# A change to a kernel

A Trainium2 kernel in raw Bass. Each change is traced through the code before it is run; then its result is given, and at the end why.

## The inputs

From the reference program:

~~~python
D_MODEL = 2048
BATCH = 1
SEQ = 256
DEPTH = 1
DEC_BATCH = 8
DEC_SEQ = 1
PAST_LEN = 2048
PAGE_SIZE = 128
F32 = jnp.float32
HEAD_DIM = 128
RET_HEADS = D_MODEL // (2 * HEAD_DIM)
NSA_HEADS = D_MODEL // (2 * HEAD_DIM)
NSA_KV_HEADS = 2
RET_W = RET_HEADS * HEAD_DIM
NSA_W = NSA_HEADS * HEAD_DIM
KV_W = NSA_KV_HEADS * HEAD_DIM
MIX_W = RET_W + NSA_W
RET_CHUNK = 128
RET_ROPE_THETA = 10000.0
ROPE_THETA = 500000.0
ROT_DIM = HEAD_DIM // 4
CMP_BLOCK = 64
SEL_TOPK = 16
WINDOW = 512
WIN_Q_BLOCK = 128
SEL_Q_BLOCK = 64
N_GROUPS = 4
EXPERTS_PER_GROUP = 8
N_EXPERTS = N_GROUPS * EXPERTS_PER_GROUP
EXPERT_TOPK = 2
D_EXPERT = 512
MOE_BLOCK = 128
LN_EPS = 1e-5
GN_EPS = 1e-5
NEG = -1e30
DEEPNORM_ALPHA = (2 * DEPTH) ** 0.25
DEEPNORM_BETA = (8 * DEPTH) ** -0.25
SPLITS = (RET_W, RET_W, RET_W, RET_W, NSA_W, KV_W, KV_W, KV_W, KV_W, KV_W, KV_W, NSA_HEADS * 3)
IN_W = sum(SPLITS)
kernel_name = 'retnet_nsa_hymba_hmoe_deepnorm_step'
~~~

The reference program's inputs, by name, type and shape:

~~~text
x_prompt: float32 [1, 256, 2048]
x_sample: float32 [8, 1, 2048]
cache_cmp_k: float32 [1, 160, 128, 2, 128]
cache_cmp_v: float32 [1, 160, 128, 2, 128]
cache_sel_k: float32 [1, 160, 128, 2, 128]
cache_sel_v: float32 [1, 160, 128, 2, 128]
cache_win_k: float32 [1, 8, 512, 2, 128]
cache_win_v: float32 [1, 8, 512, 2, 128]
state_ret: float32 [1, 8, 8, 128, 128]
page_table: int32 [8, 16]
w_in: float32 [1, 2048, 6680]
w_cmp_k: float32 [1, 64, 128]
w_cmp_v: float32 [1, 64, 128]
ret_gn_g: float32 [1, 1024]
w_o: float32 [1, 2048, 2048]
ln1_g: float32 [1, 2048]
ln1_b: float32 [1, 2048]
w_group: float32 [1, 2048, 4]
b_group: float32 [1, 4]
w_expert: float32 [1, 2048, 32]
b_expert: float32 [1, 32]
w_gate: float32 [1, 32, 2048, 512]
w_up: float32 [1, 32, 2048, 512]
w_down: float32 [1, 32, 512, 2048]
ln2_g: float32 [1, 2048]
ln2_b: float32 [1, 2048]
~~~

## The kernel

This version passes the check below. Parts that the changes do not touch are left out, as marked.

~~~python
from contextlib import ExitStack
import numpy as np
import concourse.bass as bass
from concourse import mybir
F32 = mybir.dt.float32
I32 = mybir.dt.int32
ALU = mybir.AluOpType
F32R = mybir.dt.float32r
ACT = mybir.ActivationFunctionType
AX_X = mybir.AxisListType.X
P = 128
D = 2048
KT = D // P
NP_TOK, NS_TOK = 256, 8
T = NP_TOK + NS_TOK
TOK = ((0, 128), (128, 128), (256, 8))
DH = 128
H = 8
KV = 2
# ... lines 20 to 24 left out
CHUNK = 512
# ... lines 26 to 30 left out
NG, EPG, NE, DE = 4, 8, 32, 512
BS = 64
NOVER = 2 * T // BS
NB = NE + NOVER
FAR = 65536.0
SCALE = DH ** -0.5
ALPHA = 2.0 ** 0.25
# ... lines 38 to 53 left out
def constants():
# ... lines 55 to 61 left out
    (cr, sr), (cn, sn) = _rope_table(places, DH, 10000.0), _rope_table(places, DH // 4, 500000.0)
    twice = lambda t: np.concatenate([t.T, t.T], 0)
    crossed = np.concatenate([sr.T, -sr.T], 0)
    half = np.arange(16)
# ... lines 66 to 80 left out
    last = slot == BS - 1
# ... lines 82 to 98 left out
    row = np.arange(64)
# ... lines 100 to 114 left out
class Counter:
    def __init__(self, eng, sem):
        self.eng, self.sem, self.base, self.k, self.i, self.per = eng, sem, 0, 0, None, 0
    def enter(self, i, per):
        self.base, self.k, self.i, self.per = self.base + self.k, 0, i, per
    def leave(self, turns):
        assert self.k == self.per, (self.k, self.per)
        self.base, self.k, self.i = self.base + self.per * turns, 0, None
    def value(self):
        return self.base + self.k if self.i is None else self.i * self.per + (self.base + self.k)
    def link(self, ins):
        ins.then_inc(self.sem, 1)
        self.k += 1
        self.eng.wait_ge(self.sem, self.value())
class Memory:
    pass
def view(base, first, *dims):
    v = base[:, first:first + int(np.prod(dims))]
    if len(dims) == 1:
        return v
    names = "abcd"[:len(dims)]
    return v.rearrange(f"p ({' '.join(names)}) -> p {' '.join(names)}", **dict(zip(names, dims)))
class Taker:
    def __init__(self, base, first, end):
        self.base, self.at, self.end = base, first, end
    def __call__(self, *dims):
        v = view(self.base, self.at, *dims)
        self.at += int(np.prod(dims))
        assert self.at <= self.end, (self.at, self.end)
        return v
RING, PROJ = 0, 20480
WORK = PROJ + 2 * IN_W
KVC = WORK + 7168
CONST = KVC + 1024
MISC = CONST + 3200
XT0 = 47816
END = XT0 + KT * T
KEEP = 850
SLOT = 4 * CHUNK
# ... lines 154 to 160 stand in the diff
    c + 2 * DH * r for r in range(4) for c in (RQ, RK, RV, RG))
N_TILES = 2 * len(GROUP_COLS)
Q_TILE, R_TILE = 12, 20
FRONT_SLOTS = 6
G_Q, G_RQ, G_RK, G_KV5, G_KVW, G_RV, G_RG = range(7)
N_WIN = 6
def phase_f(nc, a, o, m, sem):
    arena, ps, ft, cst = m.arena, m.ps, m.xt, m.cst
    _, CP = constants()[0]
    c_ = lambda n, r=P: cst[0:r, CP[n][0]:CP[n][0] + CP[n][1]]
    ident = c_("ident")
    take = Taker(arena, 0, KVC)
    ring = take(FRONT_SLOTS, KT, DH)
    x = take(KT, T)
    gath, wsl = take(16, KV * DH), take(16, DH)
    wrep = take(2, DH)
    w_gl, gl_sb = take(KT, 32), take(T)
    tok = take(6, 2, KV * DH)
    cw = take(2, 2, KV * DH)
    kt, ck_t, v_t = take(2, KV, T), take(KV, T), take(2, NP_TOK)
# ... lines 181 to 184 left out
    mx, nm, sm, rc = (take(2, 2, 3) for _ in range(4))
# ... lines 186 to 193 left out
    stats, agg, rstd = take(2, 2, 6), take(2, 2, 2), take(2, 2)
    gn_t = take(H)
    page_of, half_of, gather_row, eighth = (take(n).bitcast(I32) for n in (2, 8, 8, NS_TOK))
    s_t, rows = m.s_t, m.rows
# ... lines 198 to 203 left out
    S = {n: sem(n) for n in names.split()}
# ... lines 205 to 214 left out
    with nc.Block() as block:
        @block.sync
        def _(sp):
            for part in (0, 1):
                sp.dma_start(x[:, 8 * part:8 * part + 8, :],
                             a["x_t"].rearrange("p (k t) -> p k t", k=KT)[:, 8 * part:8 * part + 8, :]).then_inc(loaded[part], 16)
            for n in range(N_TILES):
                if n >= FRONT_SLOTS:
                    sp.wait_ge(S["tile_done"], n - FRONT_SLOTS + 1)
                col = GROUP_COLS[n // 2] + DH * (n % 2)
                sp.dma_start(ring[:, n % FRONT_SLOTS], w_in[:, :, col:col + DH]).then_inc(w_full[n % FRONT_SLOTS], 16)
            sp.wait_ge(S["gath_free"], 17)
            sp.wait_ge(S["wsl_free"], 9)
# ... lines 228 to 230 left out
        def _(pool):
            pool.memset(zero, 0.0).then_inc(S["zero_ready"], 1)
            pool.memset(w_gl, 0.0).then_inc(S["zero_ready"], 1)
            for g in (0, 1):
                src = a["page_table"][4 * g:4 * g + 4, :].rearrange("s n -> (s n)").unsqueeze(1).unsqueeze(2)
                pool.dma_start(page_of[:, g:g + 1], src.broadcast_to([64, 2, 1])).then_inc(S["rows_in"], 16)
# ... lines 237 to 243 left out
            for kind in (0, 1):
                for quarter in range(4):
                    pool.wait_ge(S["wsl_free"], 4 * kind + quarter + 1)
                    pool.dma_start(wsl, a[("w_cmp_k", "w_cmp_v")[kind]][quarter * 16:quarter * 16 + 16, :]
                                   .unsqueeze(0).broadcast_to([P, 16, DH])).then_inc(S["wsl_in"], 16)
# ... lines 249 to 264 left out
        def _(act):
# ... lines 266 to 268 left out
            act.dma_start(w_gl[:, :, 0:NGL], a["w_gl"].rearrange("p (k n) -> p k n", k=KT)).then_inc(S["gl_in"], 16)
# ... lines 270 to 277 left out
            def tok_out(p):
                act.wait_ge(S["k_tok"], p + 1)
                A.copy(tok[:, p], ps[:, 2 + p % 2, :].rearrange("p (t c) -> p t c", t=2)).then_inc(S["tok_in"], 1)
# ... lines 281 to 284 left out
            def take_tile(n):
                act.wait_ge(S["tile_done"], n + 1)
                bank = ps[:, n % 2, 0:T]
                if n < 4:
                    A.copy(kt[:, n // 2, n % 2], bank).then_inc(S["a_free"], 1)
                elif n < 6:
                    A.copy(ck_t[:, n % 2], bank).then_inc(S["a_free"], 1)
                elif n < Q_TILE:
# ... lines 293 to 295 left out
                    A.copy(v_t[:, n % 2], bank[:, 0:NP_TOK]).then_inc(S["a_free"], 1)
                elif n < R_TILE:
# ... lines 298 to 300 left out
                    A.copy(q_t[:, i % 3], bank).then_inc(S["a_free"], 1)
                else:
                    r, j = (n - R_TILE) // 8, (n - R_TILE) % 8
                    h = 2 * r + j % 2
                    if j in (4, 5):
# ... lines 306 to 308 left out
                        A.copy(rv_t[:, j % 2], bank[:, 0:NP_TOK]).then_inc(S["a_free"], 1)
                    elif j in (6, 7):
# ... lines 311 to 313 left out
                        A.activation(rg_t[:, j % 2], bank[:, 0:NP_TOK], ACT.Silu).then_inc(S["a_free"], 1)
# ... lines 315 to 323 left out
            def retained(h):
# ... lines 325 to 327 left out
                A.activation(k_dec[:, u], ps[:, 2 + u, 256:512].rearrange("p (t d) -> p t d", t=2), ACT.Copy,
                             scale=c_("k_dec")[:, h:h + 1]).then_inc(S["r_kv"], 1)
            for n in range(N_TILES + 3):
# ... lines 331 to 336 left out
                if n == 10:
                    act.wait_ge(S["c4_ready"], 1)
                    A.copy(kc4, ps[:, 4, 0:8].rearrange("p (k b) -> p k b", k=KV))
                    A.copy(vc4[0:4, :], ps[0:4, 4, 256:512]).then_inc(S["c4_in"], 1)
                if n == 12:
                    act.wait_ge(S["gl_done"], 1)
                    A.copy(gl_sb, ps[:, 4, 0:T]).then_inc(S["gl_ev"], 1)
                if n == 13:
                    act.wait_ge(S["gl_fold"], 1)
                    A.activation(gates, ps[:, 5, 0:64].rearrange("p (t c) -> p t c", t=2)[:, :, 0:NGL], ACT.Sigmoid)
                    A.activation(gate_s[0:NS_TOK], ps[0:NS_TOK, 5, 64:64 + NGL], ACT.Sigmoid).then_inc(S["gates_in"], 1)
                    act.wait_ge(S["gates_in"], 1)
                    act.dma_start(m.ps_g, gate_s[0:NS_TOK]).then_inc(S["gate_out"], 16)
# ... lines 350 to 353 left out
                if Q_TILE + 3 <= n < R_TILE + 3:
                    act.wait_ge(S["n_pt"], n - Q_TILE - 2)
                    A.copy(prob_t[:, 0:512], ps[:, 4, :]).then_inc(S["a_pt"], 1)
# ... lines 357 to 362 left out
                if Q_TILE + 3 <= n < R_TILE + 3:
                    i = n - Q_TILE - 3
                    act.wait_ge(S["n_o"], i + 1)
                    A.copy(ft[:, H + i, 0:NP_TOK], ps[:, 7, 0:NP_TOK]).then_inc(S["n_out"], 1)
                if n >= R_TILE + 6:
                    r, j = (n - R_TILE) // 8, (n - R_TILE) % 8
                    if j in (6, 7):
                        h = 2 * r + j - 6
                        act.wait_ge(S["r_var"], h + 1)
                        A.activation(rstd[:, h % 2], agg[:, h % 2, :, 1], ACT.Sqrt, bias=c_("eps")).then_inc(S["r_std"], 1)
            act.wait_ge(S["s_rows"], 1)
            A.copy(rows[0:64, 0:3, :], ps[0:64, 2, 0:384].rearrange("p (g d) -> p g d", g=3))
            A.copy(rows[0:32, 3, :], ps[0:32, 2, 384:512]).then_inc(S["s_rows_in"], 1)
            act.wait_ge(S["s_rows_in"], 1)
            act.dma_start(m.ps_v.rearrange("s (h d) -> (s h) d", d=DH), rows[0:64, 0, :]).then_inc(S["s_kept"], 16)
            act.dma_start(m.kv5_d.rearrange("s x d -> (s x) d"), rows[0:64, 2, :]).then_inc(S["s_kept"], 16)
            act.dma_start(m.kvw_d.rearrange("s x d -> (s x) d"), rows[0:32, 3, :]).then_inc(S["s_kept"], 16)
# ... lines 380 to 388 left out
        def _(v):
# ... lines 390 to 398 left out
            def rope_full(n):
# ... lines 400 to 404 left out
                bank = ps[:, n % 2, 0:T]
# ... lines 406 to 408 left out
                v.sem_inc(S["v_free"], 1)
                v.tensor_tensor(by_head(G_RK if is_k else G_RQ)[:, h], r_tmp[0][:, NP_TOK:T], r_tmp[1][:, NP_TOK:T], ALU.add)
                done.link(v.tensor_tensor(out[:, 0:NP_TOK], r_tmp[0][:, 0:NP_TOK], r_tmp[1][:, 0:NP_TOK], ALU.add))
                v.sem_inc(S["r_k" if is_k else "r_q"], 1)
# ... lines 413 to 425 left out
            def shares(i):
# ... lines 427 to 438 left out
                v.sem_inc(S["n_prob"], 1)
            def masked(h):
                v.wait_ge(S["r_tr"], h + 1)
                v.tensor_tensor(att[:, h % 2], ps[:, 4 + h % 2, 0:256].rearrange("p (c i) -> p c i", c=2),
                                c_("dmask")[:, h * P:(h + 1) * P].unsqueeze(1).broadcast_to([P, 2, P]), ALU.mult).then_inc(S["r_attd"], 1)
# ... lines 444 to 448 left out
            def normed(h):
                u = h % 2
                v.wait_ge(S["r_o"], h + 1)
                bank = ps[:, 4 + u]
# ... lines 453 to 457 left out
                v.bn_aggr(agg[:, u, 1], stats[:, u, 1]).then_inc(S["r_var"], 1)
# ... lines 459 to 461 left out
                v.tensor_scalar(o_n[:, u, 1], o1[:, u], agg[:, u, 1, 0:1], rstd[:, u, 1:2], ALU.subtract, ALU.mult).then_inc(S["r_on"], 1)
# ... lines 463 to 467 left out
            def pool_step(n):
# ... lines 469 to 477 left out
                v.sem_inc(S["gath_free"], 1)
                if g:
                    v.sem_inc(S["wsl_free"], 1)
            v.wait_ge(S["rows_in"], 16 * (4 + NS_TOK))
# ... lines 482 to 486 left out
            v.sem_inc(S["wsl_free"], 1)
            v.sem_inc(S["gath_free"], 1)
# ... lines 489 to 540 left out
        def _(pe):
            def half(n, part):
# ... lines 543 to 738 left out
def phase_s(nc, a, o, m, sem):
    arena, ps, xt, ident, tr = m.arena, m.ps, m.xt, m.cst[:, 0:P], m.s_t
    (_, CP), (_, CS), _ = constants()
# ... lines 742 to 757 left out
    stats, agg, std = w(6), w(2), w(1)
# ... lines 759 to 773 left out
    S = {n: sem(n) for n in names.split()}
# ... lines 775 to 777 left out
    with nc.Block() as block:
        @block.sync
        def _(sp):
# ... lines 781 to 801 left out
            for b in (6, 7):
                sp.wait_ge(S["s_vst"], b - 5)
                window_in(sp, a, m, NS_TOK + b)
            for n in range(3):
                sp.wait_ge(st_out[n], 16 * len(range(n, NS_TOK, 3)))
        @block.gpsimd
        def _(pool):
# ... lines 809 to 820 left out
        def _(act):
# ... lines 822 to 830 left out
            A.copy(kct.rearrange("p a b -> p (a b)"), ps[:, 1, :]).then_inc(S["s_kct_in"], 1)
            def exps(h):
                act.wait_ge(S["s_nm"], h + 1)
                A.activation(prob[:, h, :], prob[:, h, :], ACT.Exp, bias=nm[:, h, 0:1], accum_out=sums[:, h, 0:1])
                A.activation(probw[:, h, :], probw[:, h, :], ACT.Exp, bias=nm[:, h, 1:2], accum_out=sums[:, h, 1:2]).then_inc(S["s_exp"], 1)
            def turned_probs(h):
                act.wait_ge(S["s_pt"], h + 1)
                A.copy(pt[:, h], ps[:, h, :].rearrange("p (j r) -> p j r", j=4)).then_inc(S["s_pt_a"], 1)
            def keep_out(q):
                act.wait_ge(S["s_vst"], 2 * q + 2)
                A.copy(outs[:, 2 * q:2 * q + 2, :], ps[:, 4 + q, :].rearrange("p (b d) -> p b d", b=2)).then_inc(S["s_out_a"], 1)
            for i in range(2 * NS_TOK):
                if i >= 2:
                    act.wait_ge(S["s_scored"], i - 1)
                for c in range(5):
                    n = 5 * i + c
                    act.wait_ge(S["s_turned"], n + 1)
                    A.copy(keys_t[:, i % 2, c], ps[:, 5 + n % 3, :]).then_inc(S["s_keys"], 1)
                if i == 2:
                    act.wait_ge(S["s_cmax"], 1)
                    A.activation(prob_c[0:64, :], prob_c[0:64, :], ACT.Exp, bias=cn[0:64], accum_out=csum[0:64]).then_inc(S["s_cexp"], 1)
# ... lines 852 to 858 left out
            A.activation(std[0:64, :], agg[0:64, 1:2], ACT.Sqrt, bias=m.cst[0:64, CP["eps"][0]:CP["eps"][0] + 1]).then_inc(S["s_std"], 1)
            turned_probs(1)
            act.wait_ge(S["s_ft"], 1)
            A.copy(xt[:, 0:H, NP_TOK:T], ps[:, 2, 256:320].rearrange("p (s h) -> p h s", h=H)).then_inc(S["s_ftin"], 1)
            keep_out(2)
            act.wait_ge(S["s_ot"], 1)
            A.copy(xt[:, H:2 * H, NP_TOK:T], ps[:, 0, 0:64].rearrange("p (s h) -> p h s", h=H)).then_inc(S["s_fin"], 1)
# ... lines 866 to 868 left out
        def _(v):
# ... lines 870 to 975 left out
            v.bn_aggr(agg[0:64, :], stats[0:64, :]).then_inc(S["s_var"], 1)
# ... lines 977 to 985 left out
        def _(pe):
            id64 = ident[0:64, 0:64]
            def turns(i):
                b, kv = i // 2, i % 2
                for c in range(5):
# ... lines 991 to 997 left out
                    for j in range(4):
                        rows = pages[b % 4][:, 4 * c + j, :] if c < 4 else windows[:, b % N_WIN, j * KV * DH:(j + 1) * KV * DH]
# ... lines 1000 to 1018 left out
            def turn_peaks(h):
# ... lines 1020 to 1022 left out
                pe.transpose(ps[0:2, 3, 0:P], mx[:, h, :], ident).then_inc(S["s_mxt"], 1)
            def turn_back(h):
# ... lines 1025 to 1027 left out
                pe.transpose(ps[:, 3, 404:406], m_row[0:2, :], ident[0:2, 0:2]).then_inc(S["s_back"], 1)
# ... lines 1029 to 1041 left out
            def values(b):
                h, u, i = b // 4, b % 4, NS_TOK + b
                cols = slice((b % 2) * 256, (b % 2) * 256 + 256)
                if b == 0:
                    pe.wait_ge(S["s_keys"], 10 * NS_TOK)
# ... lines 1047 to 1113 left out
            pe.transpose(ps[0:64, 2, 0:DH], ot_r, ident).then_inc(S["s_or"], 1)
# ... lines 1115 to 1122 left out
            values(5)
            fold(1)
            values(6)
            values(7)
            fold(2)
            fold(3).then_inc(S["s_ot"], 1)
def phase_m(nc, a, o, m, sem):
    arena, ps, xt = m.arena, m.ps, m.xt
    _, _, (cr, CR) = constants()
    r_ = lambda n, r=P: m.cr[0:r, CR[n][0]:CR[n][0] + CR[n][1]]
# ... lines 1133 to 1158 stand in the diff
    slot_of = [big(3, P), big(3, P)]
    rows_of = [big(3, 2 * NB), big(3, 2 * NB)]
    big = Taker(arena, XT0, END)
    xs = big(KT, BS)
    hb = big(DE)
    hs = big(DE // P, BS)
# ... lines 1165 to 1172 stand in the diff
    fills = [0] * NSLOT
    w_o = a["w_o"].rearrange("(k p) n -> p k n", p=P)
    wg = a["w_gate"].rearrange("e (p k) f -> e p k f", p=P)
    wu = a["w_up"].rearrange("e (p k) f -> e p k f", p=P)
    wd = a["w_down"].rearrange("e (k p) f -> e p k f", p=P)
    y_halves = m.y_d.rearrange("t (a c) -> (t a) c", a=2)
    n_wo = 16
    spare = [s for s in range(NSLOT) if s not in ((n_wo + 12 * NE) % NSLOT, (n_wo + 12 * NE + 1) % NSLOT)]
    def chunk_slot(e, j):
        c = n_wo + 12 * e + j
# ... lines 1183 to 1189 left out
    ln2 = [ring[:, s] for s in ln2_slot]
    y_at = [[ring[:, spare[12 - 6 + 3 * k + t]] for t in range(3)] for k in (0, 1)]
    with nc.Block() as block:
        def extra(eng):
            eng.wait_ge(S["c_idx"], 2)
            return eng.value_load(m.over[0:1, NOVER:NOVER + 1], min_val=0, max_val=NOVER)
        @block.sync
        def _(sp):
            def weights(e, eid, j):
                s, _ = chunk_slot(e, j)
                if j < 8:
                    src = (wg, wu)[j % 2][eid, :, 4 * (j // 2):4 * (j // 2) + 4, :]
                    sp.dma_start(ring[:, s].rearrange("p (k f) -> p k f", k=4), src).then_inc(full[s], 16)
# ... lines 1203 to 1211 stand in the diff
                    if c >= NSLOT:
                        sp.wait_ge(S["used"], c - NSLOT + 1)
                    weights(e, e, j)
            for k, name in enumerate(("ln2_g", "ln2_b")):
                sp.wait_ge(S["used"], n_wo + 12 * NE + k - NSLOT + 1)
                sp.dma_start(ln2[k], a[name].broadcast_to([P, D])).then_inc(S["f_ln"], 16)
            n_over = extra(sp)
            for i in range(NOVER):
                with sp.If(n_over > i):
                    eid = sp.value_load(m.over[0:1, i:i + 1], min_val=0, max_val=NE - 1)
                    sp.wait_ge(S["used"], n_wo + 12 * (NE + i))
                    for j in range(12):
                        weights(NE + i, eid, j)
            sp.wait_ge(S["d_ys"], n_over * 16 + 16 * NE)
            for t, (t0, n) in enumerate(TOK):
                for k in (0, 1):
                    sp.dma_start(y_at[k][t][0:n, :], m.y_d[k * T + t0:k * T + t0 + n, :]).then_inc(S[f"f_y{t}"], 16)
            sp.wait_ge(S["f_st"], 48)
        @block.gpsimd
        def _(pool):
# ... lines 1232 to 1236 left out
            def scatter(e, index):
                pool.wait_ge(S["d_ye"], e + 1)
                pool.indirect_dma_start(
                    out=y_halves, out_offset=bass.IndirectOffsetOnAxis(ap=index, axis=0), in_=ye, in_offset=None,
                    bounds_check=4 * T + 1, oob_is_err=False).then_inc(S["d_ys"], 16)
            pool.wait_ge(S["c_idx"], 1)
            pool.wait_ge(S["c_hst"], 48)
            gather(0, m.src[0:BS, 0:1])
            gather(1, m.src[0:BS, 1:2])
            for e in range(NE):
                if e + 2 < NE:
                    pool.wait_ge(S["d_xt"], e + 1)
                    gather(e + 2, m.src[0:BS, e + 2:e + 3])
                scatter(e, m.dst[:, e:e + 1])
            n_over = extra(pool)
            for i in range(NOVER):
                with pool.If(n_over > i):
                    pool.wait_ge(S["d_xt"], NE + i)
                    gather(NE + i, m.src[0:BS, NE + i:NE + i + 1])
                    scatter(NE + i, m.dst[:, NE + i:NE + i + 1])
# ... lines 1257 to 1279 stand in the diff
            A.activation(sel, sel, ACT.Exp).then_inc(S["c_exp"], 1)
            act.wait_ge(S["c_idx"], 1)
            def expert(e):
                act.wait_ge(S["used"], n_wo + 12 * e + 8)
                A.activation(hb[BS:P, :], ps[0:BS, 0, :], ACT.Silu).then_inc(S["d_sil"], 1)
                act.wait_ge(S["d_ht"], e + 1)
                A.copy(hs, ps[:, 1, 0:4 * BS].rearrange("p (k s) -> p k s", s=BS)).then_inc(S["d_hs"], 1)
                act.wait_ge(S["used"], n_wo + 12 * e + 12)
                if e:
                    act.wait_ge(S["d_ys"], 16 * e)
                bank = 4 + 2 * (e % 2)
# ... lines 1291 to 1296 stand in the diff
                with act.If(n_over > i):
                    expert(NE + i)
            for t, (_, n) in enumerate(TOK):
                act.wait_ge(S["f_mv"], t + 1)
                A.activation(rstd[0:n, t:t + 1], agg[0:n, t, 1:2], ACT.Sqrt, bias=r_("eps", n)).then_inc(S["f_std"], 1)
            for t, (t0, n) in enumerate(TOK):
                act.wait_ge(S["f_o"], t + 1)
                dst = o["y_s"].rearrange("a b d -> (a b) d") if t == 2 else o["y_p"][0, t0:t0 + n, :]
                act.dma_start(dst, h[0:n, t, :]).then_inc(S["f_st"], 16)
# ... lines 1306 to 1340 stand in the diff
            def first_max(out, vals, top, desc, n):
                done.link(v.tensor_reduce(top, vals, AX_X, ALU.max))
                done.link(v.tensor_tensor(out, vals, b3(top, n), ALU.is_equal))
                done.link(v.tensor_tensor(out, out, desc.unsqueeze(1).broadcast_to([P, 3, n]), ALU.mult))
                done.link(v.tensor_reduce(tm, out, AX_X, ALU.max))
                done.link(v.tensor_tensor(out, out, b3(tm, n), ALU.is_equal))
            first_max(goh, gl, gm, r_("desc4"), NG)
            v.tensor_tensor(pg, gl, b3(gm, NG), ALU.subtract).then_inc(S["c_gx"], 1)
            e4 = lg[:, :, NG:].rearrange("p t (g e) -> p t g e", g=NG)
            for t in range(3):
                last = v.tensor_tensor(el[:, t], e4[:, t], goh[:, t].unsqueeze(2).broadcast_to([P, NG, EPG]), ALU.mult)
# ... lines 1352 to 1356 left out
            v.tensor_tensor(sel, sel, b3(em, EPG), ALU.subtract).then_inc(S["c_sub"], 1)
            v.wait_ge(S["c_exp"], 2)
# ... lines 1359 to 1375 left out
            v.tensor_tensor(sums[:, 1], sums[:, 0], both[:, 2], ALU.add).then_inc(S["c_e"], 1)
# ... lines 1377 to 1385 left out
            v.wait_ge(S["c_cum"], 1)
# ... lines 1387 to 1390 left out
            v.tensor_copy(nb_w[0:NE, :], nb_t[0:NE, :].broadcast_to([NE, P])).then_inc(S["c_nb"], 1)
# ... lines 1392 to 1402 left out
            v.wait_ge(S["c_bs"], 1)
# ... lines 1404 to 1413 left out
            for k in (0, 1):
                for t in range(3):
                    v.tensor_scalar(rows_of[k][:, t, 0:NB], r_("blocks"), blk[:, k, t:t + 1], tok1[:, k, t:t + 1], ALU.is_equal, ALU.mult)
                    last = v.tensor_scalar(rows_of[k][:, t, NB:2 * NB], r_("blocks"), blk[:, k, t:t + 1], gate_w[:, k, t:t + 1], ALU.is_equal, ALU.mult)
            last.then_inc(S["c_rows"], 1)
            v.wait_ge(S["c_tab"], 1)
            rows = ps[:, 7, 0:NB]
            v.tensor_scalar(dst_f, rows, 2.0, r_("half2"), ALU.mult, ALU.add)
            done.link(v.tensor_scalar(none_f, rows, 0.0, r_("none_dst"), ALU.is_equal, ALU.mult))
            done.link(v.tensor_tensor(dst_f, dst_f, none_f, ALU.add))
            v.tensor_copy(m.dst, dst_f)
            done.link(v.tensor_scalar(none_f, rows, 0.0, r_("none_src"), ALU.is_equal, ALU.mult))
            done.link(v.scalar_tensor_tensor(none_f, rows, -1.0, none_f, ALU.add, ALU.add))
            done.link(v.tensor_scalar(src_f, rows, T + 0.5, -float(T), ALU.is_gt, ALU.mult))
            done.link(v.tensor_tensor(src_f, src_f, none_f, ALU.add))
            v.tensor_copy(m.gate, ps[:, 7, NB:2 * NB])
            v.tensor_copy(m.src, src_f).then_inc(S["c_idx"], 1)
            done.link(v.tensor_tensor(endb, base, nb_rep, ALU.add))
            done.link(v.tensor_tensor(ge[0:1], endb[0:1].unsqueeze(1).broadcast_to([1, NOVER, NE]),
                                      r_("over", 1).unsqueeze(2).broadcast_to([1, NOVER, NE]), ALU.is_le))
            done.link(v.tensor_reduce(over_f[0:1, 0:NOVER], ge[0:1], AX_X, ALU.add))
            done.link(v.tensor_scalar(over_f[0:1, 0:NOVER], over_f[0:1, 0:NOVER], float(NE - 1), None, ALU.min))
            done.link(v.tensor_copy(over_f[0:1, NOVER:NOVER + 1], endb[0:1, NE - 1:NE]))
# ... lines 1437 to 1451 stand in the diff
            n_over = extra(v)
            for i in range(NOVER):
                with v.If(n_over > i):
                    turned(NE + i)
                    expert(NE + i)
            v.wait_ge(S["f_ln"], 32)
            for t, (_, n) in enumerate(TOK):
                v.wait_ge(S[f"f_y{t}"], 32)
                for k in (0, 1):
                    done.link(v.tensor_tensor(h[0:n, t], h[0:n, t], y_at[k][t][0:n, :], ALU.add))
# ... lines 1462 to 1468 stand in the diff
                done.link(v.scalar_tensor_tensor(h[0:n, t], h[0:n, t], agg[0:n, t, 0:1], ln2[0][0:n, :], ALU.subtract, ALU.mult))
# ... lines 1470 to 1502 stand in the diff
                pe.matmul(ps[:, 5, 32 * t:32 * t + 32], r_("before"), both[:, t], start=True, stop=(t == 0))
                if t:
                    pe.matmul(ps[:, 5, 32 * t:32 * t + 32], r_("ones"), both[:, 0] if t == 1 else sums[:, 0], start=False, stop=True)
            pe.matmul(ps[0:NE, 6, 0:1], sums[:, 1], r_("ones")[:, 0:1], start=True, stop=True)
            pe.matmul(ps[:, 6, 32:64], r_("ones"), sums[:, 1], start=True, stop=True).then_inc(S["c_cum"], 1)
            pe.wait_ge(S["c_nb"], 1)
            pe.matmul(ps[:, 6, 64:96], nb_w[0:NE, :], r_("lt32", NE), start=True, stop=True).then_inc(S["c_bs"], 1)
            pe.wait_ge(S["c_rows"], 1)
            for k in (0, 1):
# ... lines 1512 to 1514 left out
            last.then_inc(S["c_tab"], 1)
            id64 = ident[0:BS, 0:BS]
            def turn_tokens(e):
                pe.wait_ge(d_xg[e % 2], 16 * (e // 2 + 1))
                rows = xg[0:BS, e % 2].rearrange("s (p k) -> s k p", k=KT)
                for k in range(KT):
                    last = pe.transpose(ps[:, 2 + k // 8, (k % 8) * BS:(k % 8 + 1) * BS], rows[:, k, :], id64)
                last.then_inc(S["d_xt"], 1)
            def expert(e, ahead):
                pe.wait_ge(S["d_xs"], e + 1)
                if e:
                    pe.wait_ge(S["d_hb"], e)
                for i in range(4):
                    slots = []
                    for j in (2 * i, 2 * i + 1):
                        s, filled = chunk_slot(e, j)
                        pe.wait_ge(full[s], filled)
# ... lines 1532 to 1536 left out
                    for u in (0, 1):
                        last[u].then_inc(S["used"], 1)
                if ahead:
                    turn_tokens(e + 1)
                pe.wait_ge(S["d_hb"], e + 1)
                for f in range(4):
                    last = pe.transpose(ps[:, 1, f * BS:(f + 1) * BS], hb[BS:P, f * P:(f + 1) * P], ident[BS:P, BS:P])
                last.then_inc(S["d_ht"], 1)
                pe.wait_ge(S["d_hs"], e + 1)
                if e >= 2:
                    pe.wait_ge(S["d_ye"], e - 1)
                for f in range(4):
                    s, filled = chunk_slot(e, 8 + f)
                    pe.wait_ge(full[s], filled)
# ... lines 1551 to 1553 left out
                    last.then_inc(S["used"], 1)
# ... lines 1555 to 1562 left out
def trunk(nc, a, o, upto=9):
    with ExitStack() as ctx:
        m = Memory()
        keep_t = ctx.enter_context(nc.sbuf_tensor("keep", [P, KEEP], F32))
        m.arena = ctx.enter_context(nc.sbuf_tensor("arena", [P, END], F32))
        m.ps = ctx.enter_context(nc.psum_tensor("ps", [P, 8, 512], F32))
        def sem(name):
            return ctx.enter_context(nc.semaphore(name))
        def dram(name, shape, dt=F32):
            return nc.dram_tensor(name, shape, dt).ap()
        m.xt = view(m.arena, XT0, KT, T)
# ... lines 1574 to 1576 left out
        m.s_t, m.rows = m.small(7, 64), m.small(4, DH)
# ... lines 1578 to 1589 left out
        m.cr = keep(constants()[2][0].shape[1])
# ... lines 1591 to 1608 left out
def host_layout(i):
    f = np.ascontiguousarray
    i = {k: np.asarray(v) for k, v in i.items()}
    (cp, _), (cs, _), (cr, _) = constants()
# ... lines 1613 to 1616 left out
    half = np.tile(4 * (p % 2) + q, (1, 2)).astype(np.int32)
# ... lines 1618 to 1628 left out
        "w_r": tiles(np.concatenate([i["w_group"][0], i["w_expert"][0]], 1)),
# ... lines 1630 to 1643 left out
~~~

## The check

Each version is built for the chip and then run in the instruction-level simulator with its race detector on. The run must end, and the outputs must be finite and agree with the reference within bounds. A version can fail by a data race, a semaphore race, a deadlock, NaN or inf, wrong values, a read of memory that it has not written, or a refusal by the build. The simulator fills memory that was never written with NaN and refuses most reads of bytes that still belong to an earlier tile.

## Change 1, to the kernel above

~~~diff
--- before.py
+++ after.py
@@ -154,7 +154,7 @@
 NSLOT = 17
 H0 = NSLOT * SLOT
 LN0 = H0 + 3 * D
-WR0 = LN0 + 2 * D
+WR0 = LN0 + KT * T
 TMP0 = WR0 + KT * (NG + NE)
 KV_COLS = (SK, WK, CK, CV, SV, WV)
 GROUP_COLS = KV_COLS + tuple(NQ + 2 * DH * r for r in range(4)) + tuple(
@@ -1133,26 +1133,31 @@
     ident = r_("ident")
     ring = view(arena, 0, NSLOT, SLOT)
     h = view(arena, H0, 3, D)
-    ln = view(arena, LN0, 2, D)
+    ht = view(arena, LN0, KT, T)
     xg = view(arena, LN0, 2, D)
     w_r = view(arena, WR0, KT, NG + NE)
-    ht = xt
-    sm = Taker(arena, TMP0, XT0)
-    smp = sm(KT, 32)
-    stats, agg, rstd = sm(3, 4, 6), sm(3, 2), sm(3)
-    bias, lg = sm(NG + NE), sm(3, NG + NE)
+    n_lg = NG + NE
+    lasting = Taker(arena, XT0 - 44, XT0)
+    agg, rstd, shift, gb_x = lasting(3, 2), lasting(3), lasting(3), lasting(2, KT)
+    ln1 = view(arena, WR0, 2, D // 2)
+    sm = Taker(arena, TMP0, XT0 - 44)
+    stats = sm(3, KT, 6)
+    gb_r, cols = sm(2, KT), sm(2)
+    spread, lg_t = sm(2, n_lg), sm(T)
+    ge = sm(NOVER, NE)
+    gb_in, diag = view(ge.rearrange("p a b -> p (a b)"), 0, P), view(ge.rearrange("p a b -> p (a b)"), P, 2, n_lg)
+    bias, lg = sm(n_lg), sm(3, n_lg)
     gm, gs, tm, goh, pg = sm(3), sm(3), sm(3), sm(3, NG), sm(3, NG)
     el, sel = sm(3, NG, EPG), sm(3, EPG)
     em, es, m1, m2 = sm(3), sm(3), sm(3), sm(3)
     oh = [sm(3, EPG), sm(3, EPG)]
     e12 = [sm(3, NG, EPG), sm(3, NG, EPG)]
     both, sums = sm(3, NE), sm(2, NE)
-    nb_t, nb_w, base, endb = sm(1), sm(P), sm(NE), sm(NE)
+    nb_t, nb_w, base, endb = sm(1), lg_t[:, 0:P], sm(NE), sm(NE)
     nb_rep = sm(NE)
     prod = sm(3, NE)
     rank, turn, eid, ovb, more, blk = (sm(2, 3) for _ in range(6))
     gate_w = sm(2, 3)
-    ge = sm(NOVER, NE)
     over_f = sm(NOVER + 1)
     dst_f, src_f, none_f = sm(NB), sm(NB), sm(NB)
     big = Taker(arena, XT0, END)
@@ -1165,8 +1170,8 @@
     ye = big(D // 2)
     cur = big(2).bitcast(I32)
     names = (
-        "c_in c_x c_smp c_acc c_mv c_std c_h c_hst c_ht c_hti c_lg c_gx c_sub c_exp c_e c_cum c_nb c_bs c_rows c_tab c_idx "
-        "used d_xt d_xs d_sil d_hb d_ht d_hs d_ye d_ys d_seen f_ln f_y0 f_y1 f_y2 f_mv f_std f_o f_st ")
+        "c_in c_x0 c_x1 c_x2 c_x3 c_gbt c_gb c_bcol c_gw c_cols c_diag c_spread c_hp c_tr c_rows_in c_lt c_lt_in c_mv c_std c_h c_hst c_lg c_gx c_sub c_exp c_e c_cum c_nb c_bs c_rows c_tab c_idx "
+        "used d_xt d_xs d_sil d_hb d_ht d_hs d_ye d_ys d_seen d_ln d_ln_free f_ln f_y0 f_y1 f_y2 f_mv f_std f_o f_st ")
     S = {n: sem(n) for n in names.split()}
     full = [sem(f"full{j}") for j in range(NSLOT)]
     d_xg = [sem("d_xg0"), sem("d_xg1")]
@@ -1203,9 +1208,7 @@
                 else:
                     sp.dma_start(ring[:, s], wd[eid, :, j - 8, :]).then_inc(full[s], 16)
             for c in range(n_wo):
-                n4, q = c // 4, c % 4
-                sp.dma_start(ring[:, c].rearrange("p (k n) -> p k n", k=4),
-                             w_o[:, 4 * q:4 * q + 4, n4 * CHUNK:(n4 + 1) * CHUNK]).then_inc(full[c], 16)
+                sp.dma_start(ring[:, c].rearrange("p (k n) -> p k n", k=KT), w_o[:, :, c * P:(c + 1) * P]).then_inc(full[c], 16)
             for e in range(NE):
                 for j in range(12):
                     c = n_wo + 12 * e + j
@@ -1257,23 +1260,30 @@
         @block.scalar
         def _(act):
             A = nc.scalar
+            for part in range(4):
+                act.dma_start(ht[:, 4 * part:4 * part + 4, :],
+                              a["x_t"].rearrange("p (k t) -> p k t", k=KT)[:, 4 * part:4 * part + 4, :]).then_inc(S[f"c_x{part}"], 16)
+                if part == 0:
+                    act.dma_start(m.cr, a["const_r"]).then_inc(S["c_in"], 16)
+                    act.dma_start(w_r, a["w_r"].rearrange("p (k n) -> p k n", k=KT)).then_inc(S["c_in"], 16)
+                    for j, name in enumerate(("ln1_g", "ln1_b")):
+                        act.dma_start(gb_in[KT * j:KT * j + KT, :], a[name].rearrange("a (k p) -> (a k) p", p=P)).then_inc(S["c_in"], 16)
+                        act.dma_start(gb_x[:, j, :], a[name].rearrange("a (p k) -> p (a k)", p=P)).then_inc(S["c_in"], 16)
+                    act.dma_start(bias, a["b_r"].broadcast_to([P, n_lg])).then_inc(S["c_in"], 16)
+            for n in range(KT):
+                act.wait_ge(S["c_tr"], n + 1)
+                cols_n = slice(n * P, (n + 1) * P)
+                A.copy(h[:, 0:2, cols_n], ps[:, 2 + n % 2, 0:2 * P].rearrange("p (t c) -> p t c", t=2))
+                A.copy(h[0:NS_TOK, 2, cols_n], ps[0:NS_TOK, 2 + n % 2, 2 * P:3 * P]).then_inc(S["c_rows_in"], 1)
+            act.wait_ge(S["c_lt"], 1)
+            A.copy(lg_t[0:n_lg, :], ps[0:n_lg, 4, 0:T]).then_inc(S["c_lt_in"], 1)
+            act.wait_ge(S["c_mv"], 1)
+            A.activation(rstd, agg[:, :, 1], ACT.Sqrt, bias=r_("eps")).then_inc(S["c_std"], 1)
+            act.wait_ge(S["c_h"], 1)
             for t, (t0, n) in enumerate(TOK):
-                act.dma_start(h[0:n, t, :], a["x"][t0:t0 + n, :]).then_inc(S["c_x"], 16)
-            act.dma_start(m.cr, a["const_r"]).then_inc(S["c_in"], 16)
-            act.dma_start(w_r, a["w_r"].rearrange("p (k n) -> p k n", k=KT)).then_inc(S["c_in"], 16)
-            act.dma_start(bias, a["b_r"].broadcast_to([P, NG + NE])).then_inc(S["c_in"], 16)
-            act.dma_start(ln[:, 0, :], a["ln1_g"].broadcast_to([P, D])).then_inc(S["c_in"], 16)
-            act.dma_start(ln[:, 1, :], a["ln1_b"].broadcast_to([P, D])).then_inc(S["c_in"], 16)
-            act.wait_ge(S["c_in"], 80)
-            for t, (_, n) in enumerate(TOK):
-                act.wait_ge(S["c_mv"], t + 1)
-                A.activation(rstd[0:n, t:t + 1], agg[0:n, t, 1:2], ACT.Sqrt, bias=r_("eps", n)).then_inc(S["c_std"], 1)
-            for t, (t0, n) in enumerate(TOK):
-                act.wait_ge(S["c_h"], t + 1)
+                A.activation(h[0:n, t], h[0:n, t], ACT.Identity, bias=shift[0:n, t:t + 1], scale=rstd[0:n, t:t + 1]).then_inc(S["c_h"], 1)
+                act.wait_ge(S["c_h"], t + 2)
                 act.dma_start(m.h_d[t0:t0 + n, :], h[0:n, t, :]).then_inc(S["c_hst"], 16)
-            for k in range(KT):
-                act.wait_ge(S["c_ht"], k + 1)
-                A.copy(ht[:, k, :], ps[:, k % 2, 0:T]).then_inc(S["c_hti"], 1)
             act.wait_ge(S["c_gx"], 1)
             A.activation(pg, pg, ACT.Exp).then_inc(S["c_exp"], 1)
             act.wait_ge(S["c_sub"], 1)
@@ -1291,6 +1301,10 @@
                 A.activation(ye.rearrange("p (a c) -> p a c", a=2), ps[:, bank:bank + 2, :], ACT.Copy,
                              scale=m.gate[:, e:e + 1]).then_inc(S["d_ye"], 1)
             for e in range(NE):
+                if e in (1, 3):
+                    act.wait_ge(S["d_ln_free"], e // 2 + 1)
+                    for j, name in enumerate(("ln1_g", "ln1_b")):
+                        act.dma_start(ln1[:, j, :], a[name][:, e // 2 * D // 2:(e // 2 + 1) * D // 2].broadcast_to([P, D // 2])).then_inc(S["d_ln"], 16)
                 expert(e)
             n_over = extra(act)
             for i in range(NOVER):
@@ -1306,35 +1320,49 @@
         @block.vector
         def _(v):
             done = m.dve
-            done.link(v.memset(smp, 0.0))
-            v.tensor_copy(smp[:, :, 0:NS_TOK], xt[:, :, NP_TOK:T]).then_inc(S["c_smp"], 1)
-            v.wait_ge(S["c_x"], 48)
-            for n4 in range(4):
-                v.wait_ge(S["used"], 4 * (n4 + 1))
-                cols = slice(n4 * CHUNK, (n4 + 1) * CHUNK)
-                row, bank = h[0:NS_TOK, 2, cols], 3 * (n4 % 2) + 2
-                done.link(v.scalar_tensor_tensor(row, row, ALPHA, ps[0:NS_TOK, bank, :], ALU.mult, ALU.add))
-                for t in (0, 1):
-                    v.scalar_tensor_tensor(h[:, t, cols], h[:, t, cols], ALPHA, ps[:, 3 * (n4 % 2) + t, :], ALU.mult, ALU.add)
-                for j in (1, 2):
-                    done.link(v.tensor_tensor(row, ps[32 * j:32 * j + NS_TOK, bank, :], row, ALU.add))
-                v.tensor_tensor(row, ps[96:96 + NS_TOK, bank, :], row, ALU.add).then_inc(S["c_acc"], 1)
-                v.wait_ge(S["c_acc"], n4 + 1)
-                for t, (_, n) in enumerate(TOK):
-                    last = v.bn_stats(stats[0:n, t, n4, :], h[0:n, t, cols])
-            done.link(last)
-            v.wait_ge(S["c_in"], 80)
+            done.link(v.memset(agg, 1.0))
+            v.wait_ge(S["c_in"], 112)
+            v.wait_ge(S["c_gbt"], 1)
+            done.link(v.tensor_copy(gb_r.rearrange("p j k -> p (j k)"), ps[:, 5, 0:2 * KT]))
+            v.sem_inc(S["c_gb"], 1)
+            v.wait_ge(S["c_bcol"], 1)
+            v.tensor_tensor(w_r, w_r, gb_r[:, 0].unsqueeze(2).broadcast_to([P, KT, n_lg]), ALU.mult).then_inc(S["c_gw"], 1)
+            v.wait_ge(S["c_cols"], 1)
+            done.link(v.tensor_copy(cols[0:n_lg, :], ps[0:n_lg, 5, 64:66]))
+            for j in (0, 1):
+                last = v.tensor_scalar(diag[0:n_lg, j], ident[0:n_lg, 0:n_lg], cols[0:n_lg, j:j + 1], None, ALU.mult)
+            last.then_inc(S["c_diag"], 1)
+            v.wait_ge(S["c_spread"], 1)
+            v.tensor_copy(spread[:, 0], ps[:, 5, 128:128 + n_lg])
+            v.tensor_tensor(spread[:, 1], ps[:, 5, 128 + n_lg:128 + 2 * n_lg], bias, ALU.add)
+            def row_stats(n):
+                v.wait_ge(S["c_rows_in"], n + 1)
+                for t, (_, rows) in enumerate(TOK):
+                    last = v.bn_stats(stats[0:rows, t, n, :], h[0:rows, t, n * P:(n + 1) * P])
+                return last
+            for n in range(KT):
+                if n % 4 == 0:
+                    v.wait_ge(S[f"c_x{n // 4}"], 16)
+                v.wait_ge(S["used"], n + 1)
+                v.scalar_tensor_tensor(ht[:, n, :], ht[:, n, :], ALPHA, ps[:, n % 2, 0:T], ALU.mult, ALU.add).then_inc(S["c_hp"], 1)
+                if n >= 2:
+                    row_stats(n - 2)
+            row_stats(KT - 2)
+            done.link(row_stats(KT - 1))
             for t, (_, n) in enumerate(TOK):
-                v.bn_aggr(agg[0:n, t, :], stats[0:n, t].rearrange("p a b -> p (a b)")).then_inc(S["c_mv"], 1)
-            for t, (_, n) in enumerate(TOK):
-                v.wait_ge(S["c_std"], t + 1)
-                done.link(v.reciprocal(rstd[0:n, t:t + 1], rstd[0:n, t:t + 1]))
-                done.link(v.scalar_tensor_tensor(h[0:n, t], h[0:n, t], agg[0:n, t, 0:1], ln[0:n, 0], ALU.subtract, ALU.mult))
-                v.scalar_tensor_tensor(h[0:n, t], h[0:n, t], rstd[0:n, t:t + 1], ln[0:n, 1], ALU.mult, ALU.add).then_inc(S["c_h"], 1)
+                last = v.bn_aggr(agg[0:n, t, :], stats[0:n, t].rearrange("p a b -> p (a b)"))
+            last.then_inc(S["c_mv"], 1)
             done.link(v.memset(lg, 0.0))
+            v.wait_ge(S["c_std"], 1)
+            done.link(v.reciprocal(rstd, rstd))
+            done.link(v.tensor_scalar(shift, agg[:, :, 0], -1.0, None, ALU.mult))
             v.wait_ge(S["c_lg"], 1)
             for t, (_, n) in enumerate(TOK):
-                last = v.tensor_tensor(lg[0:n, t], ps[0:n, 2 + t, 0:NG + NE], bias[0:n, :], ALU.add)
+                last = v.scalar_tensor_tensor(lg[0:n, t], spread[0:n, 0], shift[0:n, t:t + 1], ps[0:n, 5, t * n_lg:(t + 1) * n_lg], ALU.mult, ALU.add)
+            done.link(last)
+            v.tensor_tensor(shift, shift, rstd, ALU.mult).then_inc(S["c_h"], 1)
+            for t, (_, n) in enumerate(TOK):
+                last = v.scalar_tensor_tensor(lg[0:n, t], lg[0:n, t], rstd[0:n, t:t + 1], spread[0:n, 1], ALU.mult, ALU.add)
             done.link(last)
             gl = lg[:, :, 0:NG]
             b3 = lambda t, n: t.unsqueeze(2).broadcast_to([P, 3, n])
@@ -1437,15 +1465,26 @@
             v.tensor_copy(m.over[0:1, :], over_f[0:1, :]).then_inc(S["c_idx"], 1)
             def turned(e):
                 v.wait_ge(S["d_xt"], e + 1)
-                v.tensor_copy(xs.rearrange("p (a k) s -> p a (k s)", a=2), ps[:, 2:4, :]).then_inc(S["d_xs"], 1)
+                per_row = lambda j: gb_x[:, j].unsqueeze(2).broadcast_to([P, KT, BS])
+                turned_rows = ps[:, 2:4, :].rearrange("p a (k s) -> p (a k) s", s=BS)
+                done.link(v.tensor_tensor(xs, turned_rows, per_row(0), ALU.mult))
+                v.tensor_tensor(xs, xs, per_row(1), ALU.add).then_inc(S["d_xs"], 1)
             def expert(e):
                 v.wait_ge(S["d_sil"], e + 1)
                 v.tensor_tensor(hb[BS:P, :], hb[BS:P, :], ps[BS:P, 0, :], ALU.mult).then_inc(S["d_hb"], 1)
+            def residual(part):
+                half = slice(part * D // 2, (part + 1) * D // 2)
+                v.wait_ge(S["d_ln"], 32 * (part + 1))
+                v.wait_ge(S["c_hst"], 48)
+                for t, (_, n) in enumerate(TOK):
+                    done.link(v.scalar_tensor_tensor(h[0:n, t, half], h[0:n, t, half], ALPHA, ln1[0:n, 0], ALU.mult, ALU.mult))
+                    last = v.scalar_tensor_tensor(h[0:n, t, half], ln1[0:n, 1], ALPHA, h[0:n, t, half], ALU.mult, ALU.add)
+                last.then_inc(S["d_ln_free"], 1)
             turned(0)
-            v.wait_ge(S["c_hst"], 48)
-            for t, (_, n) in enumerate(TOK):
-                v.tensor_scalar(h[0:n, t], h[0:n, t], ALPHA, None, ALU.mult)
+            v.sem_inc(S["d_ln_free"], 1)
             for e in range(NE):
+                if e in (2, 4):
+                    residual(e // 2 - 1)
                 expert(e)
                 if e + 1 < NE:
                     turned(e + 1)
@@ -1462,7 +1501,7 @@
                 for c in range(4):
                     last = v.bn_stats(stats[0:n, t, c, :], h[0:n, t, c * CHUNK:(c + 1) * CHUNK])
                 done.link(last)
-                v.bn_aggr(agg[0:n, t, :], stats[0:n, t].rearrange("p a b -> p (a b)")).then_inc(S["f_mv"], 1)
+                v.bn_aggr(agg[0:n, t, :], stats[0:n, t, 0:4].rearrange("p a b -> p (a b)")).then_inc(S["f_mv"], 1)
             for t, (_, n) in enumerate(TOK):
                 v.wait_ge(S["f_std"], t + 1)
                 done.link(v.reciprocal(rstd[0:n, t:t + 1], rstd[0:n, t:t + 1]))
@@ -1470,33 +1509,46 @@
                 v.scalar_tensor_tensor(h[0:n, t], h[0:n, t], rstd[0:n, t:t + 1], ln2[1][0:n, :], ALU.mult, ALU.add).then_inc(S["f_o"], 1)
         @block.tensor
         def _(pe):
-            pe.wait_ge(S["c_smp"], 1)
-            for n4 in range(4):
-                if n4 >= 2:
-                    pe.wait_ge(S["c_acc"], n4 - 1)
-                for q in range(4):
-                    c = 4 * n4 + q
-                    pe.wait_ge(full[c], 16)
-                    for kk in range(4):
-                        for t, (t0, n) in enumerate(TOK[0:2]):
-                            pe.matmul(ps[0:n, 3 * (n4 % 2) + t, :], xt[:, 4 * q + kk, t0:t0 + n], ring[:, c, kk * CHUNK:(kk + 1) * CHUNK],
-                                      start=(q == 0 and kk == 0), stop=(q == 3 and kk == 3))
-                    for kk in range(4):
-                        last = pe.matmul(ps[32 * kk:32 * kk + 32, 3 * (n4 % 2) + 2, :], smp[:, 4 * q + kk, :], ring[:, c, kk * CHUNK:(kk + 1) * CHUNK],
-                                         start=(q == 0), stop=(q == 3))
-                    last.then_inc(S["used"], 1)
-            pe.wait_ge(S["c_in"], 80)
-            pe.wait_ge(S["c_h"], 3)
-            for k in range(KT):
-                if k >= 2:
-                    pe.wait_ge(S["c_hti"], k - 1)
-                for t, (t0, n) in enumerate(TOK):
-                    last = pe.transpose(ps[:, k % 2, t0:t0 + n], h[0:n, t, k * P:(k + 1) * P], ident[0:n, 0:n])
-                last.then_inc(S["c_ht"], 1)
-            pe.wait_ge(S["c_hti"], KT)
+            def spread_affine():
+                pe.wait_ge(S["c_in"], 112)
+                pe.transpose(ps[:, 5, 0:2 * KT], gb_in[0:2 * KT, :], ident[0:2 * KT, 0:2 * KT]).then_inc(S["c_gbt"], 1)
+                pe.wait_ge(S["c_gb"], 1)
+                for k in range(KT):
+                    last = pe.matmul(ps[0:n_lg, 5, 65:66], w_r[:, k, :], gb_r[:, 1, k:k + 1], start=(k == 0), stop=(k == KT - 1))
+                last.then_inc(S["c_bcol"], 1)
+                pe.wait_ge(S["c_gw"], 1)
+                for k in range(KT):
+                    last = pe.matmul(ps[0:n_lg, 5, 64:65], w_r[:, k, :], r_("ones")[:, 0:1], start=(k == 0), stop=(k == KT - 1))
+                last.then_inc(S["c_cols"], 1)
+                pe.wait_ge(S["c_diag"], 1)
+                for j in (0, 1):
+                    last = pe.matmul(ps[:, 5, 128 + j * n_lg:128 + (j + 1) * n_lg], r_("ones", n_lg), diag[0:n_lg, j], start=True, stop=True)
+                last.then_inc(S["c_spread"], 1)
+            def from_tile(n):
+                pe.wait_ge(S["c_hp"], n + 1)
+                if n >= 2:
+                    pe.wait_ge(S["c_rows_in"], n - 1)
+                for t, (t0, rows) in enumerate(TOK):
+                    last = pe.transpose(ps[0:rows, 2 + n % 2, t * P:(t + 1) * P], ht[:, n, t0:t0 + rows], ident)
+                last.then_inc(S["c_tr"], 1)
+                last = pe.matmul(ps[0:n_lg, 4, 0:T], w_r[:, n, :], ht[:, n, :], start=(n == 0), stop=(n == KT - 1))
+                if n == KT - 1:
+                    last.then_inc(S["c_lt"], 1)
+            for n in range(KT):
+                pe.wait_ge(full[n], 16)
+                if n >= 2:
+                    pe.wait_ge(S["c_hp"], n - 1)
+                for k in range(KT):
+                    last = pe.matmul(ps[:, n % 2, 0:T], ring[:, n, k * P:(k + 1) * P], xt[:, k, :], start=(k == 0), stop=(k == KT - 1))
+                    if k == 7 and n >= 1:
+                        if n == 1:
+                            spread_affine()
+                        from_tile(n - 1)
+                last.then_inc(S["used"], 1)
+            from_tile(KT - 1)
+            pe.wait_ge(S["c_lt_in"], 1)
             for t, (t0, n) in enumerate(TOK):
-                for k in range(KT):
-                    last = pe.matmul(ps[0:n, 2 + t, 0:NG + NE], ht[:, k, t0:t0 + n], w_r[:, k, :], start=(k == 0), stop=(k == KT - 1))
+                last = pe.matmul(ps[0:n, 5, t * n_lg:(t + 1) * n_lg], lg_t[0:n_lg, t0:t0 + n], ident[0:n_lg, 0:n_lg], start=True, stop=True)
             last.then_inc(S["c_lg"], 1)
             pe.wait_ge(S["c_e"], 1)
             for t in range(3):
~~~

### Trace

1. The diff in order.
 - Constants: `WR0 = LN0 + KT * T`.
 - Buffers: `ln` goes. `ht` moves to LN0, sharing with `xg`. `lasting` holds `agg`, `rstd`, `shift`, `gb_x`. `ln1` sits at WR0. `nb_w` aliases `lg_t`; `gb_in` and `diag` alias `ge`.
 - Names: c_x0..3, c_gbt to c_lt_in, d_ln and d_ln_free are added; c_x, c_smp, c_acc, c_ht and c_hti go.
 - sync: `w_o` chunks become 128 columns by all 16 k.
 - scalar: new loads, row copies from banks 2/3, a copy from bank 4, an Identity normalisation, and `ln1` loads at e = 1 and 3.
 - vector: affine spreading in bank 5, the residual into `ht`, 16-chunk statistics, new logits, `turned` with an affine, `residual(part)`, and a final `bn_aggr` over 0:4.
 - tensor: transposed projection in banks 0/1, transposes in 2/3, logits in 4, bank 5 small products.

2. Does the space close? H0 = 17*2048 = 34816, LN0 = 40960, WR0 = 45184, TMP0 = 45760, and the `sm` end is 47772, leaving 2012 words. NOVER = 528//64 = 8 and NB = 40. The sum runs: stats 288, gb_r+cols 322, spread 394, lg_t 658, ge 914, bias 950, lg 1058, gm/gs/tm 1067, goh/pg 1091, el 1187, sel 1211, em..m2 1223, oh 1271, e12 1463, both/sums 1623, nb_t 1624, base/endb 1688, nb_rep 1720, prod 1816, six pairs 1852, gate_w 1858, over_f 1867, three NB rows 1987. 1987 <= 2012. `lasting` is 6+3+3+32 = 44 exactly. `gb_in` and `diag` need 200 of `ge`'s 256 words.

3. Are `c_in` counts right? const_r, w_r, four affine loads and bias make 7*16 = 112, matching both `wait_ge(S["c_in"], 112)`. Each `c_x{part}` gets one 16, waited at n = 0, 4, 8, 12.

4. Projection tile: `ring[:, n, k*P:(k+1)*P]` is [K, 128 output features], `xt[:, k, :]` is [K, 264], and the output is 264 columns, within one bank. The result is feature n*128+p by token, the order `ht[:, n]` needs. The host layout of `x_t` is left out. `w_r` must be (k p), since it formerly met transposes of `h[.., k*P:(k+1)*P]`; its line is the only `tiles(` one printed. No printed line contradicts the same order for `x_t`.

5. Pipeline, could it deadlock? Tile 0: PE emits used = 1. Tile 1: after k = 7, `spread_affine` runs. PE transposes (c_gbt 1), DVE copies (c_gb 1), PE makes column 65 (c_bcol 1), DVE scales w_r (c_gw 1), PE makes column 64 (c_cols), DVE makes `diag` (c_diag), and PE spreads (c_spread). Then `from_tile(0)` waits c_hp 1, given after DVE passes used >= 1. Tile 7: before its matmuls PE needs c_hp 6; mid-tile `from_tile(6)` needs c_hp 7 and c_rows_in 5. DVE issues the tile-6 sum before `row_stats(4)`, so no cycle. Last: `from_tile(15)` needs c_hp 16 and c_rows_in 14, both reachable.

6. Could engines meet in a bank? Tile 2 overwrites bank 0 only after c_hp 1. `from_tile(2)` overwrites bank 2 after c_rows_in 1, whose increment sits on ACT's second copy of tile 0. Bank 4 is read after `c_lt`, and PE moves on after `c_lt_in`. Bank 5 is next written after that wait; DVE's spread reads precede its c_hp increments, which PE has met.

7. Could one `start` spoil another group? Columns 65 and 64 in bank 5 are finished one after the other. The Trainium skill's PSUM page says that the first matmul clears bits over the bank and quadrants, not data, so finished column 65 survives for `ps[0:n_lg, 5, 64:66]`. Bank 4's long group shares its bank with nothing, and the interleaved transposes lie in 2/3. The two spread products and three logit products are single matmuls.

8. Logit algebra: spread[0] = sum of g*w, spread[1] = b*w + bias; shift = -mean. `lg = spread0*shift + ps`, then `*rstd + spread1`. That is the layer norm followed by the router. Column 65 uses unscaled `w_r`, since DVE scales only after `c_bcol`; column 64 and the bank-4 products use scaled `w_r`. Identity matmul of `lg_t[0:36, t0:..]` gives [tokens, 36].

9. Unwritten bytes: `A.activation(rstd, agg[:, :, 1]...)` covers partitions 8 to 127 of t = 2, which `v.memset(agg, 1.0)` filled. `lg` has its memset. `spread` is full; `cols`, `diag` are read on 36 partitions, as written. `h` slot 2 is read only on 8 rows.

10. DVE read-after-write: the Trainium skill's VectorE page says that the drain does not protect this. `gb_r`, `cols`, `rstd`, `shift`, the first `lg` pass and the last stats all have `done.link`. `diag` is consumed by PE. `spread`'s last write precedes the link after `row_stats(KT - 1)`. `agg` comes back through c_mv and c_std. The shift product follows the link that ends its readers.

11. Is `c_h` with two incrementers a semaphore race? DVE gives 1. ACT waits >= 1, then its own activations give 2, 3, 4, each waited before its store and before the next activation. Only one possible increment meets each value. `h` is overwritten after c_mv, after the statistics read it.

12. `xg` over `ht`: `gather` needs c_idx 1 and c_hst 48. PE's last `ht` read precedes c_lt, c_lt_in, c_lg and thus c_idx. `ht` spans 40960..45184 and covers `xg` to 45056, so padding rows that a gather skips hold finite values.

13. Expert input: `xg` is turned by "(p k)", and `gb_x` is "(p k)" too. `turned_rows` merges a and k: 8*64 = 512, one uniform stride. The multiply has one PSUM input and is linked before the add. Overwriting `xs` follows d_sil, after the gate/up matmuls that read it.

14. `ln1` spans 45184..47232, over `w_r` and most temporaries, but below 47772. ACT at e = 1 needs d_ln_free >= 1, raised by `v.sem_inc` after `turned(0)`. A sequencer increment might run ahead of the last `xs` add, but that add touches only `xs` and `gb_x`. Everything older on DVE is behind the `done.link` in `turned`; PE and ACT temporaries are behind c_tab and c_exp. At e = 1 columns are 0:1024 and d_ln reaches 32; DVE waits 32 at e = 2 and raises free to 2. ACT at e = 3 needs 2, loads 1024:2048, d_ln 64, waited at e = 4. No cycle arises.

15. Residual: ALPHA*h*g, linked, then ALPHA*b + that, on both halves, after c_hst 48. The final statistics use slots 0:4, with `stats` memory free of `ln1` by then. `nb_w` reuses `lg_t` after c_lg; `ge` is written long after `diag` was used.

16. Net thirteen semaphores are added; the total cannot be formed, because phase lists are left out. All new names appear in the string.

17. Weighing: no fault is found. The riskiest new access is the `ln1` load over the temporaries, closed by `done.link` in `turned(0)` before `v.sem_inc(S["d_ln_free"], 1)`. Remaining doubt lies in the unseen `x_t` layout and semaphore total. The forecast is a pass.

Verdict before the run: it passes the check (chance of passing: 84 in 100).

### Result

The version deadlocked.

~~~text
DeadlockException: Deadlock detected!
simulate(): machine quiescent with 20 timeline(s) still parked — deadlock:
  core 0 I-11059: parked on SemWait { wait: SyncWait { sync_type: semaphore, id: 163, ant_name: Some("f_st"), wait_mode: sem_ge_imm, wait_value: Some(48), wait_reg: None }, receive_overhead_ns: 0 }
  core 0 I-11069: parked on SemWait { wait: SyncWait { sync_type: semaphore, id: 97, ant_name: Some("barrier_Pool_Activation_PE_DVE_SP_release"), wait_mode: sem_ge_imm, wait_value: Some(1), wait_reg: None }, receive_overhead_ns: 12 }
  core 0 I-11075: parked on SemWait { wait: SyncWait { sync_type: semaphore, id: 96, ant_name: Some("barrier_Pool_Activation_PE_DVE_SP_gather"), wait_mode: sem_ge_imm, wait_value: Some(4), wait_reg: None }, receive_overhead_ns: 8 }
  core 0 I-6443: parked on SemWait { wait: SyncWait { sync_type: semaphore, id: 160, ant_name: Some("f_mv"), wait_mode: sem_ge_imm, wait_value: Some(1), wait_reg: None }, receive_overhead_ns: 8 }
  core 0 I-7091: parked on SemWait { wait: SyncWait { sync_type: semaphore, id: 110, ant_name: Some("dve_done"), wait_mode: sem_ge_imm, wait_value: Some(403), wait_reg: None }, receive_overhead_ns: 7 }
[cut]
~~~

## Trying a fix

SP waits for `f_st` 48 and the scalar engine for `f_mv` 1; the line parked on `dve_done` 403 is Vector's `done` counter. The rest is cut. SP has passed its `d_ys` wait, so the experts are finished. The change put `done.link` into `turned`, which is also called under `v.If(n_over > i)`. `Counter.link` adds one to `k` while the kernel is built, for all 8 overflow blocks. A skipped block increments nothing, so the links in the final loop ask for 8 - n_over more than can arrive. `f_mv`, `f_o` and `f_st` never follow. Absolute 403 rests on left-out lines. The repair needs an explicit drain between multiply and add, or a wait there whose count depends only on blocks run. A new semaphore waited at e + 1 does this, because taken blocks are consecutive; it leaves the `d_xs` counts alone. No other printed link in this phase is conditional.

~~~diff
--- before.py
+++ after.py
@@ -1172,5 +1172,5 @@
     names = (
         "c_in c_x0 c_x1 c_x2 c_x3 c_gbt c_gb c_bcol c_gw c_cols c_diag c_spread c_hp c_tr c_rows_in c_lt c_lt_in c_mv c_std c_h c_hst c_lg c_gx c_sub c_exp c_e c_cum c_nb c_bs c_rows c_tab c_idx "
-        "used d_xt d_xs d_sil d_hb d_ht d_hs d_ye d_ys d_seen d_ln d_ln_free f_ln f_y0 f_y1 f_y2 f_mv f_std f_o f_st ")
+        "used d_xt d_xm d_xs d_sil d_hb d_ht d_hs d_ye d_ys d_seen d_ln d_ln_free f_ln f_y0 f_y1 f_y2 f_mv f_std f_o f_st ")
     S = {n: sem(n) for n in names.split()}
     full = [sem(f"full{j}") for j in range(NSLOT)]
@@ -1468,5 +1468,6 @@
                 per_row = lambda j: gb_x[:, j].unsqueeze(2).broadcast_to([P, KT, BS])
                 turned_rows = ps[:, 2:4, :].rearrange("p a (k s) -> p (a k) s", s=BS)
-                done.link(v.tensor_tensor(xs, turned_rows, per_row(0), ALU.mult))
+                v.tensor_tensor(xs, turned_rows, per_row(0), ALU.mult).then_inc(S["d_xm"], 1)
+                v.wait_ge(S["d_xm"], e + 1)
                 v.tensor_tensor(xs, xs, per_row(1), ALU.add).then_inc(S["d_xs"], 1)
             def expert(e):
~~~

Each executed `turned(e)` raises `d_xm` once and waits for exactly e + 1; a skipped block touches neither, and `done` now counts only unconditional links. The wait still orders the multiply before the add, and in `turned(0)` it still stands before the `d_ln_free` increment. One more semaphore is used; `f_st` has id 163, with 19 declared after it, so 256 is likely not reached. A race or wrong value in the final part, hidden by the deadlock, is the remaining risk. A pass is likely. Chance of passing: 85 in 100.

The patched version passed the check.

The run confirms that the deadlock is gone and that the outputs agree; no chip ran the patched version. It does not bear out the absolute count 403, which the try left to unprinted lines. The patch cures the fault: every block that runs keeps its wait between multiply and add. It gives up one semaphore and no part of the change. Counting both instructions on `d_xs`, with the tensor engine waiting for 2e + 2, could serve too.

## Why change 1 failed

The code of `Counter` gives the rule: its expected value grows when a line is built, so an increment under a runtime `If` leaves every later wait short once that block is skipped. Before the change `turned` held a single copy and no link, so there was nothing to order and nothing to count. A chip would hang too, since the increments do not exist there either (not run).

The trace in hindsight. Step 13 stopped short at "The multiply has one PSUM input and is linked before the add." That is true of the order of the two instructions, but the step did not ask what the link does to the counter when its block is skipped. Step 14 leaned on the same `done.link` for the unconditional `turned(0)`, where it does hold, and step 17 named it as a safeguard; the forecast of a pass in step 17 is what proved false. No step visited `turned(NE + i)` inside `with v.If(n_over > i):`.

The printed `Counter` shows `value()` built from the Python count `self.k`, and its `enter` and `leave` rebase that count around loops; nothing of the kind surrounds the `If`. Tracing the case of skipped blocks up to the final section's `done.link` lines would have shown the fault before the run.

The space sum of step 2 (1987 of 2012) and the net thirteen semaphores of step 16 recount correctly.

To carry over. When a change adds an increment counted at build time to a helper that is also called inside a runtime `If`, trace the skipped branch and every later wait on that counter. A separate semaphore avoids the shortfall if every wait on it that runs asks only for increments that have run or will run; here that holds because the blocks that run are consecutive.
